# A change to a kernel

A Trainium2 kernel in raw Bass for eight cores. Each change is traced through the code before it is run; then its result is given, and at the end why.

## The inputs

From the reference program:

~~~python
D_MODEL = 1024
BATCH = 8
SEQ = 4096
DEPTH = 1
EPS = 1e-6
N_MEM = 256
Q_BLOCK = 128
A_HEADS = 8
A_HEAD_DIM = 64
A_WIDTH = A_HEADS * A_HEAD_DIM
DILATED_BRANCHES = ((128, 1), (512, 4), (2048, 16))
B_HEADS = 4
B_NOPE = 128
B_ROPE = 64
B_V = 128
B_WIDTH = B_HEADS * B_V
Q_LORA = 384
KV_LORA = 256
ROPE_THETA = 10000.0
MIX_WIDTH = A_WIDTH + B_WIDTH
IN_SPLITS = (A_WIDTH, A_WIDTH, A_WIDTH, Q_LORA, KV_LORA, B_ROPE)
D_IN = sum(IN_SPLITS)
SPLIT_POINTS = tuple(sum(IN_SPLITS[:i + 1]) for i in range(len(IN_SPLITS) - 1))
M_HEADS = 4
M_HEAD_DIM = 128
M_WIDTH = M_HEADS * M_HEAD_DIM
D_FF = -(-8 * D_MODEL // (3 * 256)) * 256
def setup_inputs(seed: int = 0) -> dict:
    key = jax.random.key(seed)
    ks = jax.random.split(key, 24)
    def dense(k, fan_in, fan_out):
        return jax.random.normal(k, (DEPTH, fan_in, fan_out), jnp.float32) * fan_in ** -0.5
    def gain(k, n):
        return 1.0 + 0.02 * jax.random.normal(k, (DEPTH, n), jnp.float32)
    x = jax.random.normal(ks[0], (BATCH, SEQ, D_MODEL), jnp.float32)
    mem = jax.random.normal(ks[1], (BATCH, N_MEM, D_MODEL), jnp.float32)
    offset = jax.random.randint(ks[2], (BATCH, 1), 0, 1024, dtype=jnp.int32)
    positions = jnp.arange(SEQ, dtype=jnp.int32)[None, :] + offset
    return {
        'x': x,
        'mem': mem,
        'positions': positions,
        'norm_mix': gain(ks[3], D_MODEL),
        'w_in': dense(ks[4], D_MODEL, D_IN),
        'q_norm': gain(ks[5], Q_LORA),
        'w_q_up': dense(ks[6], Q_LORA, B_HEADS * (B_NOPE + B_ROPE)),
        'kv_norm': gain(ks[7], KV_LORA),
        'w_kv_up': dense(ks[8], KV_LORA, B_HEADS * (B_NOPE + B_V)),
        'gout_a': gain(ks[9], A_WIDTH),
        'gout_b': gain(ks[10], B_WIDTH),
        'w_out': dense(ks[11], MIX_WIDTH, D_MODEL),
        'norm_mem_q': gain(ks[12], D_MODEL),
        'norm_mem_kv': gain(ks[13], D_MODEL),
        'w_mq': dense(ks[14], D_MODEL, M_WIDTH),
        'w_mkv': dense(ks[15], D_MODEL, 2 * M_WIDTH),
        'w_mo': dense(ks[16], M_WIDTH, D_MODEL),
        'norm_ffn': gain(ks[17], D_MODEL),
        'w_gate': dense(ks[18], D_MODEL, D_FF),
        'w_up': dense(ks[19], D_MODEL, D_FF),
        'w_down': dense(ks[20], D_FF, D_MODEL),
        'norm_final': 1.0 + 0.02 * jax.random.normal(ks[21], (D_MODEL,), jnp.float32),
    }
~~~

## The kernel

This version passes the check below. Parts that the changes do not touch are left out, as marked.

~~~python
import numpy as np
import concourse.bass as bass
import concourse.mybir as mybir
from concourse.bass_utils import run_bass_kernel_spmd
F32 = mybir.dt.float32
BF16 = mybir.dt.bfloat16
I32 = mybir.dt.int32
U8 = mybir.dt.uint8
ALU = mybir.AluOpType
AF = mybir.ActivationFunctionType
S = 4096
D = 1024
NCORES = 8
EPS = 1e-6
NMEM = 256
DFF = 2816
DTSIZE = {F32: 4, BF16: 2, I32: 4, U8: 1}
PI = 3.141592653589793
A_SLOPES = [2.0 ** (-(i + 1)) for i in range(8)]
SC_B = 192.0 ** -0.5
SC_M = 128.0 ** -0.5
NTILE = 23
def blk512(b):
    return slice(b * 512, (b + 1) * 512)
def tokens(t, T):
    first = T // 2 + 16 * 128 * (T % 2)
    return t[first:first + 16 * 127 + 1:16, :]
def key_tokens(L, j):
    if L == 0:
        return [128 * j + 16 * i + r for r in range(16) for i in range(8)]
    if L == 1:
        return [4 * (128 * (j % 8) + 4 * i + s) + j // 8 for s in range(4) for i in range(32)]
    return [16 * (128 * (j % 2) + i) + j // 2 for i in range(128)]
def units(t, L, sq, u0, n):
    if L == 2:
        return t[:, sq * 256 + u0 * 64:sq * 256 + (u0 + n) * 64]
    if L == 1:
        return t.rearrange("p (s r i) -> p s r i", s=4, r=4)[:, :, sq, u0 * 16:(u0 + n) * 16].rearrange("p s (u i) -> p u s i", i=16)
    return t.rearrange("p (r i) -> p r i", r=16)[:, :, u0 * 4:(u0 + n) * 4].rearrange("p r (u i) -> p u r i", i=4)
def in_units(t, L):
    if L == 2:
        return t
    if L == 1:
        return t.rearrange("p (u s i) -> p u s i", s=4, i=16)
    return t.rearrange("p (u r i) -> p u r i", r=16, i=4)
def key_block(t, L, j):
    if L == 2:
        return t[:, j * 128:(j + 1) * 128]
    if L == 1:
        return t.rearrange("p (s j i) -> p s j i", s=4, j=32)[:, :, j, :]
    return t.rearrange("p (r j i) -> p r j i", r=16, j=32)[:, :, j, :]
def a_tables():
    groups, off = [], 0
    for L in range(3):
        nk, nu = (32, 8, 2)[L], (64, 16, 4)[L]
# ... lines 56 to 67 left out
    for L in range(3):
        nu = (64, 16, 4)[L]
# ... lines 70 to 88 left out
def build():
    nc = bass.Bass("TRN2", target_bir_lowering=False)
    def din(name, shape, dt=F32):
        return nc.dram_tensor(name, list(shape), dt, kind="ExternalInput").ap()
# ... lines 93 to 114 left out
    out = nc.dram_tensor("out", [S, D], F32, kind="ExternalOutput").ap()
    wg_bf = nc.dram_tensor("wg_bf", [128, 22, 8, 128], BF16).ap()
    wu_bf = nc.dram_tensor("wu_bf", [128, 22, 8, 128], BF16).ap()
    wd_bf = nc.dram_tensor("wd_bf", [128, 22, D], BF16).ap()
    q_d = nc.dram_tensor("q_d", [128, 4, S], BF16).ap()
    k_d = nc.dram_tensor("k_d", [128, 4, S], BF16).ap()
    v_d = nc.dram_tensor("v_d", [S, 512], BF16).ap()
    lat_d = nc.dram_tensor("lat_d", [128, 8, S], BF16).ap()
    oa_d = nc.dram_tensor("oa_d", [128, 4, S], BF16).ap()
    ob_d = nc.dram_tensor("ob_d", [128, 4, S], BF16).ap()
    cs_d = nc.dram_tensor("cs_d", [2, 64, S], F32).ap()
    NB = 207 * 1024
    arena = nc.alloc_sbuf_tensor("arena", [128, NB], U8)
    psum = nc.alloc_psum_tensor("psum", [128, 4096], F32)
    ps = [psum[:, i * 512:(i + 1) * 512] for i in range(8)]
    psT = [ps[i][:, :].bitcast(BF16).rearrange("p (a b) -> p a b", a=8) for i in range(8)]
    def view(off, shape, dtype):
        n = 1
        for s_ in shape[1:]:
            n *= s_
        nb = n * DTSIZE[dtype]
        assert off % 4 == 0 and off + nb <= NB, (off, nb)
        ap = arena[0:shape[0], off:off + nb].bitcast(dtype)
        if len(shape) == 3:
            ap = ap.rearrange("p (a b) -> p a b", a=shape[1])
        elif len(shape) == 4:
            ap = ap.rearrange("p (a b c) -> p a b c", a=shape[1], b=shape[2])
        return ap
    def bcast_row(t):
        return bass.AP(t.tensor, 0, [[0, 128], [1, t.shape[1]]])
    GROUPS, STEPS, NDIST = a_tables()
    DORDER = (2, 1, 0)
# ... lines 147 to 158 left out
    dist = view(8192, [128, NDIST], BF16)
# ... lines 160 to 179 left out
    TA_ = view(S1 + 49152, [128, 512], F32)
    TB_ = view(S1 + 51200, [128, 512], F32)
    acc = [view(51968, [128, 2, S], F32), view(155392, [128, 2, S], F32)]
    kL = {1: view(84736, [128, S], BF16), 0: view(147200, [128, S], BF16)}
    qT = [view(98048, [128, S], BF16), view(188160, [128, S], BF16)]
# ... lines 185 to 204 left out
    RAWB = (0, 1, 6, 7)
# ... lines 206 to 226 left out
    X = [view(98048, [128, 4, D], F32), view(122624, [128, 4, D], F32)]
# ... lines 228 to 233 left out
    TILES = ([("q", i) for i in range(4)] + [("k", i) for i in range(4)] + [("cq", i) for i in range(3)] + [("v", i) for i in range(4)]
             + [("ckv", i) for i in range(2)] + [("kr", i) for i in range(2)] + [("pe", i) for i in range(4)])
    COL0 = {"q": 0, "k": 512, "v": 1024, "cq": 1536, "ckv": 1920, "kr": 2176}
    def taken(R):
        b, (kind, i) = R // NTILE, TILES[R % NTILE]
        if kind in ("q", "k", "v"):
            return "tA" if i % 2 == 0 else "tD", 6 * b + {"q": 0, "k": 2, "v": 4}[kind] + i // 2 + 1
        if kind in ("cq", "ckv"):
            return "lsq", 5 * b + (i if kind == "cq" else 3 + i) + 1
        return "rpA" if i % 2 == 0 else "rpB", 3 * b + (0 if kind == "kr" else 1 + i // 2) + 1
    DISTS = [(L, g, blk, off) for L in range(3) for g in range(16) for blk, off in ((b_, GROUPS[L][g][2]) for b_ in GROUPS[L][g][0])]
    def dists_at(b, k):
        n = 14 if b >= 1 else 0
        return [(b - 1) * 14 + i for i in range(n) if i * NTILE // 14 == k and (b - 1) * 14 + i < len(DISTS)]
    SLOTS = []
# ... lines 249 to 255 left out
    SLOT_OF = {key: i for i, key in enumerate(SLOTS)}
    sems = {}
    def sem(name):
        if name not in sems:
            sems[name] = nc.alloc_semaphore(name)
        return sems[name]
    def sync(e):
# ... lines 263 to 270 left out
        def load_x(b):
            for tt in range(4):
                e.wait_ge(sem("xn"), 4 * (b - 1) + tt + 1)
                e.dma_start(out=xt[tt], in_=tokens(x, 4 * b + tt)).then_inc(sem("xt%d" % tt), 16)
        def load_cs(b):
            if b >= 1:
                e.wait_ge(sem("rope"), 3 * b)
            for h in range(2):
                e.dma_start(out=cs[h * 64:h * 64 + 64, :, :], in_=cs_d[:, :, blk512(b)].rearrange("t p n -> p t n")).then_inc(sem("cs%d" % h), 16)
        def load_qk(p):
            if p >= 2:
                e.wait_ge(sem("S"), 48 * (p - 1))
            e.dma_start(out=kT[p % 2], in_=k_d[:, p, :]).then_inc(sem("qkT%d" % (p % 2)), 16)
            e.dma_start(out=qT[p % 2], in_=q_d[:, p, :]).then_inc(sem("qkT%d" % (p % 2)), 16)
        def load_v(p, o):
            n, L = 3 * p + o, DORDER[o]
            if n >= 3:
                e.wait_ge(sem("bank"), 8 * (n - 2))
            A = (16, 4, 1)[L]
            src = v_d[:, p * 128:(p + 1) * 128].rearrange("(a j i) c -> a i j c", a=A, j=32)
            for a in range(A):
                w = 128 // A
                e.dma_start(out=Vt[L][a * w:(a + 1) * w, :, :], in_=src[a]).then_inc(sem("V%d" % L), 16)
# ... lines 294 to 333 left out
        def store_oa(p, c):
            e.wait_ge(sem("on"), 4 * p + c + 1)
            cc = slice(c * 1024, (c + 1) * 1024)
            e.dma_start(out=oa_d[:, p, cc], in_=oast[c]).then_inc(sem("oas%d" % c), 16)
# ... lines 338 to 343 left out
        e.wait_ge(sem("lss"), 40)
        load_qk(1)
        for p in range(4):
            if p == 3:
                e.wait_ge(sem("S"), 144)
                for b in range(4):
                    bs = slice(b * 1024, (b + 1) * 1024)
                    e.dma_start(out=ckvnT[:, :, bs], in_=lat_d[:, 3:5, bs]).then_inc(sem("lat%d" % b), 16)
            if p >= 1:
                store_oa(p - 1, 0)
            if p < 3:
                load_v(p + 1, 0)
            if p >= 1:
                store_oa(p - 1, 1)
                store_oa(p - 1, 2)
            if p < 3:
                load_v(p + 1, 1)
            if p >= 1:
                store_oa(p - 1, 3)
            if p < 3:
                load_v(p + 1, 2)
            if p < 2:
                load_qk(p + 2)
        for b in range(4):
            bs = slice(b * 1024, (b + 1) * 1024)
            e.dma_start(out=cqnT[:, :, bs], in_=lat_d[:, 0:3, bs]).then_inc(sem("lat%d" % b), 16)
        e.dma_start(out=kpeT, in_=lat_d[:, 5, :]).then_inc(sem("pel"), 16)
        e.wait_ge(sem("S"), 176)
        for p in range(2):
            e.dma_start(out=qpe[p], in_=lat_d[:, 6 + p, :]).then_inc(sem("pel"), 16)
        for c in range(4):
            store_oa(3, c)
        for c in range(4):
            e.wait_ge(sem("oas%d" % c), 64)
        for mt in range(2):
            e.dma_start(out=xm[mt], in_=mem[mt * 128:(mt + 1) * 128, :]).then_inc(sem("memx"), 16)
        e.dma_start(out=gkvb, in_=bcast_row(g_memkv)).then_inc(sem("gkvb"), 16)
        def load_x2(n, tt):
            if n >= 2:
                e.wait_ge(sem("st%d" % tt), 16 * (n - 1))
            e.dma_start(out=X[n % 2][:, tt, :], in_=tokens(x, 4 * n + tt)).then_inc(sem("xl%d" % (n % 2)), 16)
        def load_mix(n):
            if n >= 1:
                e.wait_ge(sem("o1"), 8 * n)
            e.dma_start(out=mix[:, 0:4, :], in_=oa_d[:, :, blk512(n)]).then_inc(sem("mix"), 16)
            e.dma_start(out=mix[:, 4:8, :], in_=ob_d[:, :, blk512(n)]).then_inc(sem("mix"), 16)
        def store(g, tt):
            e.wait_ge(sem("yf"), 4 * g + tt + 1)
            e.dma_start(out=tokens(out, 4 * g + tt), in_=X[g % 2][:, tt, :]).then_inc(sem("st%d" % tt), 16)
        for q in range(16):
            if q == 8:
                e.wait_ge(sem("mkv"), 6)
            if q == 10:
                e.wait_ge(sem("obs0"), 80)
                load_mix(0)
# ... lines 399 to 421 left out
                    if g + 1 < 8 and tt > 0:
                        load_x2(g + 1, tt - 1)
                if g + 1 < 8:
                    load_x2(g + 1, 3)
            if g + 2 < 8:
                load_mix(g + 2)
        for tt in range(4):
            store(7, tt)
        for tt in range(4):
            e.wait_ge(sem("st%d" % tt), 16 * 8)
    def gpsimd(e):
        for i, (a, n) in enumerate(((0, 256), (256, 256), (512, 512), (1536, 640), (2176, 256), (1024, 512))):
            e.dma_start(out=wi[:, :, a:a + n], in_=w_in[:, :, a:a + n]).then_inc(sem("wi%d" % i), 16)
        for hp in range(2):
            e.dma_start(out=wpe[:, :, hp * 256:(hp + 1) * 256], in_=w_qup[:, :, hp * 512 + 256:hp * 512 + 512]).then_inc(sem("wpe"), 16)
        for p in range(4):
            e.wait_ge(sem("qkT%d" % (p % 2)), 32 * (p // 2 + 1))
            if p >= 1:
                e.wait_ge(sem("S"), 48 * (p - 1) + 32)
            else:
                e.wait_ge(sem("pj"), 8 * NTILE)
            e.tensor_copy(out=kL[1].rearrange("p (j s i) -> p j s i", s=4, i=32), in_=kT[p % 2].rearrange("p (s j i) -> p j s i", s=4, j=32)).then_inc(sem("kL1"), 1)
            if p >= 1:
                e.wait_ge(sem("S"), 48 * p)
            else:
                e.wait_ge(sem("dabs"), len(DISTS))
            e.tensor_copy(out=kL[0].rearrange("p (j r i) -> p j r i", r=16, i=8), in_=kT[p % 2].rearrange("p (r j i) -> p j r i", r=16, j=32)).then_inc(sem("kL0"), 1)
        e.wait_ge(sem("S"), 176)
        for hp in range(2):
            e.dma_start(out=wq[hp], in_=w_qup[:, :, hp * 512:hp * 512 + 256]).then_inc(sem("wup"), 16)
            e.dma_start(out=wkv[hp], in_=w_kvup[:, :, hp * 512:(hp + 1) * 512]).then_inc(sem("wup"), 16)
        e.wait_ge(sem("S"), 192)
        e.dma_start(out=wmkv, in_=w_mkv).then_inc(sem("wmkv"), 16)
        e.wait_ge(sem("gkvb"), 16)
        for dst, src in ((wg_bf, w_gate), (wu_bf, w_up)):
            e.dma_start(out=dst.rearrange("p j c f -> (p j) (c f)"), in_=src.rearrange("p j c f -> (p j) (c f)")).then_inc(sem("wbf"), 16)
        e.dma_start(out=wd_bf.rearrange("p j f -> (p j) f"), in_=w_down.rearrange("p j f -> (p j) f")).then_inc(sem("wbf"), 16)
        e.wait_ge(sem("mkv"), 6)
        e.dma_start(out=wmq, in_=w_mq).then_inc(sem("wm"), 16)
        e.dma_start(out=wmo, in_=w_mo).then_inc(sem("wm"), 16)
        for c in range(8):
            e.wait_ge(sem("wof"), 16 * (c + 1))
            e.tensor_scalar(out=wo[:, c, :], in0=wof, scalar1=gc[:, 5 + c:6 + c], scalar2=None, op0=ALU.mult).then_inc(sem("wog"), 1)
        e.wait_ge(sem("wbf"), 48)
        for J in range(176):
            if J >= 3:
                e.wait_ge(sem("up"), J - 2)
            e.dma_start(out=wgu[J % 3][:, 0, :, :], in_=wg_bf[:, J % 22, :, :]).then_inc(sem("wgu%d" % (J % 3)), 16)
            e.dma_start(out=wgu[J % 3][:, 1, :, :], in_=wu_bf[:, J % 22, :, :]).then_inc(sem("wgu%d" % (J % 3)), 16)
    def tensor(e):
        def transposes(t):
            e.wait_ge(sem("xn"), t + 1)
            if t >= 2:
                e.wait_ge(sem("hT"), t - 1)
            for c in range(8):
                ins = e.transpose(out=psT[t % 2][:, c, :], in_=xn[t % 4][:, c * 128:(c + 1) * 128], identity=ident)
            ins.then_inc(sem("xtr"), 1)
        def sums(b, i):
            li, first, last = (0, 0, 2) if i < 3 else (1, 3, 4)
            e.wait_ge(sem("lsq"), 5 * b + i + 1)
            if b == 0 and i == 0:
                e.wait_ge(sem("const"), 2)
            if i == first and b >= 1:
                e.wait_ge(sem("lln"), 2 * (b - 1) + li + 1)
            e.matmul(out=ps[6 + li], lhsT=ones, rhs=sqs[(5 * b + i) % 2], start=(i == first), stop=(i == last)).then_inc(sem("lss"), 1)
# ... lines 487 to 489 left out
        for b in range(8):
            e.wait_ge(sem("hT"), 4 * b + 4)
            for k, (kind, i) in enumerate(TILES):
                R = NTILE * b + k
# ... lines 494 to 504 left out
                        ins = e.matmul(out=bank, lhsT=wpe[:, c, i * 128:(i + 1) * 128], rhs=lst[b % 2][:, c, :], start=(c == 0), stop=(c == 2))
                elif kind == "v":
                    for c in range(8):
                        ins = e.matmul(out=bank, lhsT=hT[b % 2][:, c, i * 128:(i + 1) * 128], rhs=wi[:, c, 1024:1536], start=(c == 0), stop=(c == 7))
                else:
                    c0 = COL0[kind] + i * 128
                    for c in range(8):
                        ins = e.matmul(out=bank, lhsT=wi[:, c, c0:c0 + 128], rhs=hT[b % 2][:, c, :], start=(c == 0), stop=(c == 7))
                ins.then_inc(sem("pj"), 1)
                if k in (9, 10, 11, 16, 17):
                    sums(b, (9, 10, 11, 16, 17).index(k))
                if b < 7 and k in (12, 14, 16, 18):
                    transposes(4 * (b + 1) + (k - 12) // 2)
        e.wait_ge(sem("dmk"), 1)
        e.wait_ge(sem("hT"), 32)
        def scores(p, o, g):
            G, L = 48 * p + 16 * o + g, DORDER[o]
            blocks, n, off = GROUPS[L][g]
            if G >= 2:
                e.wait_ge(sem("P"), G - 1)
            elif G == 1:
                for R in (8 * NTILE - 4, 8 * NTILE - 3):
                    e.wait_ge(sem(taken(R)[0]), taken(R)[1])
            if o == 0 and g == 0:
                e.wait_ge(sem("qkT%d" % (p % 2)), 32 * (p // 2 + 1))
            if L < 2 and g == 0:
                e.wait_ge(sem("kL%d" % L), p + 1)
            for hh in range(2):
                e.matmul(out=ps[2 * (G % 2) + hh][:, 0:n], lhsT=negsl[:, 2 * p + hh, :], rhs=dist[:, off:off + n], start=True, stop=False,
                         skip_group_check=True)
            for j, sq, u0, nu, m0, col in blocks:
                for hh in range(2):
                    rows = slice(hh * 64, hh * 64 + 64)
                    ins = e.matmul(out=in_units(ps[2 * (G % 2) + hh][:, col:col + 64 * nu], L), lhsT=(kT[p % 2] if L == 2 else kL[L])[rows, j * 128:(j + 1) * 128],
                                   rhs=units(qT[p % 2][rows, :], L, sq, u0, nu), start=False, stop=True, skip_group_check=True)
            ins.then_inc(sem("S"), 1)
        def products(p, o, g):
            G, L = 48 * p + 16 * o + g, DORDER[o]
            e.wait_ge(sem("P"), G + 1)
            if g == 0:
                e.wait_ge(sem("V%d" % L), 16 * (16, 4, 1)[L] * (p + 1))
            for gg, j, col, n, bank, bcol, first, last in STEPS[L][g]:
                N = 24 * p + 8 * o + bank
                if first and N >= 2:
                    e.wait_ge(sem("ev"), N - 1)
                elif first and N == 0:
                    for R in (8 * NTILE - 2, 8 * NTILE - 1):
                        e.wait_ge(sem(taken(R)[0]), taken(R)[1])
                elif first:
                    e.wait_ge(sem("lln"), 16)
                P_ = Pt[(48 * p + 16 * o + gg) % 3]
                for hh in range(2):
                    e.matmul(out=ps[4 + 2 * (N % 2)][hh * 64:hh * 64 + 64, bcol:bcol + n], lhsT=Vt[L][:, j, hh * 64:hh * 64 + 64],
                             rhs=P_[:, hh, col:col + n], start=first, stop=last, skip_group_check=True)
                for hh in range(2):
                    ins = e.matmul(out=ps[5 + 2 * (N % 2)][hh * 64:hh * 64 + 64, bcol:bcol + n], lhsT=ones[:, 0:64],
                                   rhs=P_[:, hh, col:col + n], start=first, stop=last, skip_group_check=True)
                if last:
                    ins.then_inc(sem("bank"), 1)
        order = [(p, o, g) for p in range(4) for o in range(3) for g in range(16)]
        for i, at in enumerate(order):
            scores(*at)
# ... lines 567 to 570 left out
        def up(dst_bank, w, c0, lat, nch, cs):
            for c in range(nch):
                ins = e.matmul(out=ps[dst_bank], lhsT=w[:, c, c0:c0 + 128], rhs=lat[:, c, cs], start=(c == 0), stop=(c == nch - 1))
            return ins
        def bank_of(k):
            if k >= 4:
                e.wait_ge(sem("eA" if k % 2 == 0 else "eD"), (k - 4) // 2 + 1)
            elif k == 2:
                e.wait_ge(sem("ev"), 96)
            if k == 50:
                e.wait_ge(sem("nc5"), 8)
            return RAWB[k % 4]
        def values(hp, qb):
            nonlocal ne
            for half in range(2):
                b = bank_of(ne)
                for tt in range(2):
                    t0 = qb * 512 + (half * 2 + tt) * 128
                    for c in range(2):
                        ins = e.matmul(out=ps[b][:, tt * 256:(tt + 1) * 256], lhsT=ckvnT[:, c, t0:t0 + 128], rhs=wkv[hp][:, c, 256:512],
                                       start=(c == 0), stop=(c == 1))
                ins.then_inc(sem("uq"), 1)
                ne += 1
        def slot_free(i):
            if i >= 3:
                e.wait_ge(sem("P5"), i - 2)
        def S5(q, kt0):
            hp, cs = q // 8, blk512(q % 8)
            for kt in (kt0, kt0 + 1):
                sl = SLOT_OF[q, kt]
                slot_free(sl)
                for i in range(2):
                    e.matmul(out=ps[2 * (sl % 3) + i], lhsT=kn[i][:, kt * 128:(kt + 1) * 128], rhs=qn[i][:, cs], start=True, stop=False)
            for kt in (kt0, kt0 + 1):
                sl = SLOT_OF[q, kt]
                for i in range(2):
                    rows = slice(i * 64, i * 64 + 64)
                    ins = e.matmul(out=ps[2 * (sl % 3) + i], lhsT=kpeT[rows, kt * 128:(kt + 1) * 128], rhs=qpe[hp][rows, cs], start=False, stop=True)
                ins.then_inc(sem("S5"), 1)
        def D5(q):
            sl = SLOT_OF[q, None]
            slot_free(sl)
            e.wait_ge(sem("ah"), q + 1)
            b0 = 2 * (sl % 3) if q < 15 else 0
            for i in range(2):
                ins = e.matmul(out=ps[b0 + i], lhsT=ones32, rhs=accH[:, i * 512:(i + 1) * 512], start=True, stop=True)
            ins.then_inc(sem("den5"), 1)
        def PV5(q, kt0):
            G = q * 16 + kt0 // 2
            if kt0 == 0 and q >= 1:
                e.wait_ge(sem("nc5"), q)
            for t in range(2):
                kt = kt0 + t
                e.wait_ge(sem("P5"), SLOT_OF[q, kt] + 1)
                for i in range(2):
                    ins = e.matmul(out=ps[6 + i], lhsT=vtok[:, kt, i * 128:(i + 1) * 128], rhs=PT5[G % 3][:, t, i * 512:(i + 1) * 512],
                                   start=(kt == 0), stop=(kt == 31))
            ins.then_inc(sem("PV5"), 1)
# ... lines 629 to 672 left out
            e.wait_ge(sem("pel"), 48)
# ... lines 674 to 681 left out
        def mix_sums(n, c):
# ... lines 683 to 689 left out
            for tt in range(4):
                col = 2 * tt + c // 4
                ins = e.matmul(out=ps[3][:, col:col + 1], lhsT=sqm[c % 2][:, tt * 128:(tt + 1) * 128], rhs=ones[:, 0:1],
                               start=(c == 0 and tt == 0), stop=(c == 7), skip_group_check=True)
            ins.then_inc(sem("mss"), 1)
        def front(n, k):
# ... lines 696 to 735 left out
            if 30 <= k < 34:
# ... lines 737 to 741 left out
                for mc in range(2):
                    ins = e.matmul(out=ps[4 + 2 * (h % 2) + mc], lhsT=mkkT[:, h, mc * 128:(mc + 1) * 128], rhs=mqT[:, h, :], start=True, stop=True)
                ins.then_inc(sem("S6"), 1)
            if 35 <= k < 39:
# ... lines 746 to 750 left out
                for hp in range(2):
                    for i in range(2):
                        for mc in range(2):
                            ins = e.matmul(out=ps[4 + 2 * (tt % 2) + hp][:, i * 130:i * 130 + 129],
                                           lhsT=PT6[:, 2 * hp + i, mc * 512 + tt * 128:mc * 512 + tt * 128 + 128], rhs=mvv[:, mc, 2 * hp + i, 0:129],
                                           start=(i == 0 and mc == 0), stop=(mc == 1), skip_group_check=True)
                ins.then_inc(sem("PV6"), 1)
            if 40 <= k < 42:
# ... lines 759 to 791 left out
        def ffn(g, k):
# ... lines 793 to 802 left out
            elif k < 44:
# ... lines 804 to 809 left out
                ins.then_inc(sem("up"), 1)
            else:
                q, part = (k - 44) // 2, k % 2
                tt, half = q // 2, q % 2
# ... lines 814 to 834 left out
    def scalar(e):
        def rms1(b):
            col = slice(4 * (b % 2), 4 * (b % 2) + 4)
            e.wait_ge(sem("ss"), 4 * b + 4)
            e.activation(out=small[:, col], in_=small[:, col], func=AF.Ln, bias=EPS, scale=1.0 / D).then_inc(sem("rl"), 1)
            e.wait_ge(sem("rl"), b + 1)
            e.activation(out=small[:, col], in_=small[:, col], func=AF.Exp, scale=-0.5).then_inc(sem("rs"), 1)
        def hT_out(t):
            b = t // 4
            e.wait_ge(sem("xtr"), t + 1)
            if t == 4:
                e.wait_ge(sem("const"), 11)
            e.copy(out=hT[b % 2][:, :, t % 4 * 128:(t % 4 + 1) * 128], in_=psT[t % 2]).then_inc(sem("hT"), 1)
        def stage_free(name, b):
            if b >= 2:
                e.wait_ge(sem("%s%d" % (name, b % 2)), 16 * (b // 2))
        def dabs(n):
            L, g, (j, sq, u0, nu, m0, col), off = DISTS[n]
            if n == 0:
                e.wait_ge(sem("const"), 14)
                e.wait_ge(sem("csd"), 256)
            c = slice(off + col, off + col + 64 * nu)
            e.activation(out=in_units(dist[:, c], L), in_=units(posq, L, sq, u0, nu), func=AF.Abs,
                         bias=negposk[:, L * 32 + j:L * 32 + j + 1], scale=1.0).then_inc(sem("dabs"), 1)
        def latent_rstd(b, li):
            e.wait_ge(sem("lss"), 5 * b + (3, 5)[li])
            if 2 * b + li >= 1:
                e.wait_ge(sem("lat"), 5 * b + (0, 3)[li])
            e.activation(out=rstd1, in_=ps[6 + li], func=AF.Ln, bias=EPS, scale=1.0 / (384, 256)[li]).then_inc(sem("lln"), 1)
            e.wait_ge(sem("lln"), 2 * b + li + 1)
            e.activation(out=rstd1, in_=rstd1, func=AF.Exp, scale=-0.5).then_inc(sem("lrs"), 1)
        def sine(k):
            e.wait_ge(sem("ang"), (9, 9, 18)[k])
            if k == 1:
                e.wait_ge(sem("trig"), 1)
            e.activation(out=ang[(3, 2, 4)[k]], in_=ang[(2, 2, 4)[k]], func=AF.Sin, scale=(-1.0, 1.0, 1.0)[k]).then_inc(sem("trig"), 1)
# ... lines 871 to 873 left out
        for b in range(8):
            for k, (kind, i) in enumerate(TILES):
                R = NTILE * b + k
                bank = ps[2 + R % 4]
                if kind in ("q", "k", "v") and i % 2 == 0:
                    if i == 0:
                        stage_free(kind + "st", b)
                    e.wait_ge(sem("pj"), R + 1)
                    e.copy(out={"q": qst, "k": kst, "v": vst}[kind][b % 2][:, i, :], in_=bank).then_inc(sem("tA"), 1)
                if kind in ("cq", "ckv"):
                    n = 5 * b + (i if kind == "cq" else 3 + i)
                    if k == 8:
                        stage_free("lst", b)
                    e.wait_ge(sem("pj"), R + 1)
                    e.copy(out=lst[b % 2][:, n - 5 * b, :], in_=bank).then_inc(sem("lcp"), 1)
                    if n >= 2:
                        e.wait_ge(sem("lss"), n - 1)
                    e.activation(out=sqs[n % 2], in_=bank, func=AF.Square).then_inc(sem("lsq"), 1)
                if k in (11, 18):
                    latent_rstd(b, 0 if k == 11 else 1)
                if b < 7 and k == 5:
                    rms1(b + 1)
                if b < 7 and k in (13, 15, 17, 19):
                    hT_out(4 * (b + 1) + (k - 13) // 2)
                if b == 0 and k in (6, 7, 8):
                    sine(k - 6)
                for n in dists_at(b, k):
                    dabs(n)
        def exps(p, o, g):
            G = 48 * p + 16 * o + g
            n = GROUPS[DORDER[o]][g][1]
            e.wait_ge(sem("S"), G + 1)
            e.activation(out=Pt[G % 3][:, :, 0:n], in_=psum[:, 1024 * (G % 2):1024 * (G % 2) + 1024].rearrange("p (h c) -> p h c", h=2)[:, :, 0:n],
                         func=AF.Exp, scale=0.125).then_inc(sem("P"), 1)
        def log_of_sums(p, c):
            F = 4 * p + c
            if c == 0:
                e.wait_ge(sem("ev"), 24 * (p + 1))
            if F >= 1:
                e.wait_ge(sem("on"), F)
            e.activation(out=recA, in_=acc[p % 2][:, 1, c * 1024:(c + 1) * 1024], func=AF.Ln).then_inc(sem("ln"), 1)
        def reciprocals_a(p, c):
            e.wait_ge(sem("ln"), 4 * p + c + 1)
            e.activation(out=recA, in_=recA, func=AF.Exp, scale=-1.0).then_inc(sem("rec"), 1)
        for p in range(4):
            for o in range(3):
                for g in range(16):
                    exps(p, o, g)
                    i = 16 * o + g
                    if p > 0 and i in (2, 8, 14, 20):
                        log_of_sums(p - 1, (i - 2) // 6)
                    if p > 0 and i in (4, 10, 16, 22):
                        reciprocals_a(p - 1, (i - 4) // 6)
        def out_of_bank(k, dst, src):
            e.wait_ge(sem("uq"), k + 1)
            e.copy(out=dst, in_=src).then_inc(sem("eA"), 1)
        def numerators(q):
            e.wait_ge(sem("PV5"), 16 * (q + 1))
            if q >= 1:
                e.wait_ge(sem("ob"), q)
            e.copy(out=num5, in_=psum[:, 3072:4096]).then_inc(sem("nc5"), 1)
        def reciprocals(q):
            sl = SLOT_OF[q, None]
            c0 = 1024 * (sl % 3) if q < 15 else 0
            e.wait_ge(sem("den5"), q + 1)
            if q >= 1:
                e.wait_ge(sem("ob"), q)
            e.activation(out=rec5, in_=psum[:, c0:c0 + 1024], func=AF.Ln).then_inc(sem("P5"), 1)
            e.wait_ge(sem("P5"), sl + 1)
            e.activation(out=rec5, in_=rec5, func=AF.Exp, scale=-1.0).then_inc(sem("rec5"), 1)
        for hp in range(2):
# ... lines 945 to 961 left out
            if hp == 0:
                e.wait_ge(sem("on"), 16)
            else:
                for mt in range(2):
                    e.wait_ge(sem("mtr"), mt + 1)
                    e.copy(out=mkT[:, :, mt * 128:(mt + 1) * 128], in_=psT[4 + mt]).then_inc(sem("mkT"), 1)
            for q in range(hp * 8, hp * 8 + 8):
                for kt in range(32):
                    if kt == 6 and q % 8 > 0:
                        reciprocals(q - 1)
                    G = q * 16 + kt // 2
# ... lines 973 to 980 left out
                if hp == 0 and q == 5:
                    e.wait_ge(sem("msum"), 2)
                    e.activation(out=small[:, 8:10], in_=small[:, 8:10], func=AF.Ln, bias=EPS, scale=1.0 / D).then_inc(sem("mrl"), 1)
                    e.wait_ge(sem("mrl"), 1)
                    e.activation(out=small[:, 8:10], in_=small[:, 8:10], func=AF.Exp, scale=-0.5).then_inc(sem("mrs"), 1)
            numerators(hp * 8 + 7)
        nsq = 0
        def square(src, col):
            nonlocal nsq
            if nsq >= 1:
                e.wait_ge(sem("sq"), nsq)
            e.activation(out=junk2, in_=src, func=AF.Square, accum_out=small[:, col:col + 1]).then_inc(sem("sq"), 1)
            nsq += 1
        def roots(col, n, name):
            e.wait_ge(sem("sq"), nsq)
            e.activation(out=small[:, col:col + n], in_=small[:, col:col + n], func=AF.Sqrt, bias=EPS, scale=1.0 / D).then_inc(sem(name), 1)
        def mix_square(n, c):
            e.wait_ge(sem("mix"), 32 * (n + 1))
            if 8 * n + c >= 2:
                e.wait_ge(sem("mss"), 8 * n + c - 1)
            e.activation(out=sqm[c % 2], in_=mix[:, c, :], func=AF.Square).then_inc(sem("msq"), 1)
        def mix_roots(n):
            e.wait_ge(sem("mss"), 8 * n + 8)
            e.activation(out=small[:, 32 * (n % 2):32 * (n % 2) + 8], in_=ps[3][:, 0:8], func=AF.Sqrt, bias=EPS, scale=1.0 / 512).then_inc(sem("rtm"), 1)
        def final_root(g, tt):
            e.wait_ge(sem("y2"), 8 * g + 2 * tt + 2)
            square(X[g % 2][:, tt, :], 32 * (g % 2) + 16 + tt)
            roots(32 * (g % 2) + 16 + tt, 1, "rtf")
# ... lines 1009 to 1050 left out
        for g in range(-1, 8):
            for k in range(60):
# ... lines 1053 to 1057 left out
                if g >= 0 and k < 44 and k % 2 == 0:
                    J = 22 * g + k // 2
# ... lines 1060 to 1068 left out
    def vector(e):
        def c0(ins):
            ins.then_inc(sem("const"), 1)
        def square_sums(t):
            col = t % 8
            e.wait_ge(sem("xt%d" % (t % 4)), 16 * (t // 4 + 1))
            if t >= 4:
                e.wait_ge(sem("xtr"), t - 3)
                e.wait_ge(sem("xn"), t - 3)
            if t >= 8:
                e.wait_ge(sem("rs"), t // 4 - 1)
            e.scalar_tensor_tensor(out=xn[t % 4], in0=xt[t % 4], scalar=1.0, in1=xt[t % 4], op0=ALU.mult, op1=ALU.mult,
                                   accum_out=small[:, col:col + 1]).then_inc(sem("ss"), 1)
        def normed(t):
            col = t % 8
            e.wait_ge(sem("rs"), t // 4 + 1)
            e.wait_ge(sem("ss"), t + 1)
            if t == 0:
                e.wait_ge(sem("gmix"), 16)
            e.scalar_tensor_tensor(out=xn[t % 4], in0=xt[t % 4], scalar=small[:, col:col + 1], in1=gmix, op0=ALU.mult, op1=ALU.mult).then_inc(sem("xn"), 1)
        def dmask(n):
            L, g, (j, sq, u0, nu, m0, col), off = DISTS[n]
            c = slice(off + col, off + col + 64 * nu)
            e.wait_ge(sem("dabs"), n + 1)
            ins = e.tensor_tensor(out=dist[:, c], in0=dist[:, c], in1=maskb[:, L, m0 * 64:(m0 + nu) * 64], op=ALU.max)
            if n == len(DISTS) - 1:
                ins.then_inc(sem("dmk"), 1)
        nstep = 0
        def step(ins):
            nonlocal nstep
            nstep += 1
            ins.then_inc(sem("ang"), 1)
            e.wait_ge(sem("ang"), nstep)
        def angles(k):
            A, B_ = ang[2 + 2 * (k % 2)], ang[3 + 2 * (k % 2)]
            if k // 2 == 0:
                if k == 0:
                    e.wait_ge(sem("posc"), 16)
                    e.wait_ge(sem("gc"), 16)
                step(e.tensor_scalar(out=A, in0=angp, scalar1=gc[:, 13:14], scalar2=0.0 if k == 0 else PI / 2, op0=ALU.mult, op1=ALU.add))
                step(e.tensor_scalar(out=angi, in0=A, scalar1=1.0 / (2 * PI), scalar2=None, op0=ALU.mult))
                step(e.tensor_copy(out=B_, in_=angi))
            elif k // 2 == 1:
                step(e.scalar_tensor_tensor(out=A, in0=B_, scalar=-2 * PI, in1=A, op0=ALU.mult, op1=ALU.add))
                step(e.tensor_scalar(out=B_, in0=A, scalar1=PI, scalar2=-2 * PI, op0=ALU.is_gt, op1=ALU.mult))
                step(e.tensor_tensor(out=A, in0=A, in1=B_, op=ALU.add))
            else:
                step(e.tensor_scalar(out=B_, in0=A, scalar1=-PI, scalar2=2 * PI, op0=ALU.is_lt, op1=ALU.mult))
                step(e.tensor_tensor(out=A, in0=A, in1=B_, op=ALU.add))
                step(e.tensor_scalar(out=A, in0=A, scalar1=3.14159, scalar2=-3.14159, op0=ALU.min, op1=ALU.max))
        def rotate(b, n, R, dst):
            N = 3 * b + n
# ... lines 1121 to 1125 left out
            e.wait_ge(sem("pj"), R + 1)
            e.tensor_tensor(out=TA_, in0=ps[2 + R % 4], in1=cs[:, 0, :], op=ALU.mult).then_inc(sem("rpA"), 1)
            e.wait_ge(sem("pj"), R + 2)
            e.tensor_tensor(out=TB_, in0=ps[2 + (R + 1) % 4], in1=cs[:, 1, :], op=ALU.mult).then_inc(sem("rpB"), 1)
            e.wait_ge(sem("rpA"), N + 1)
            e.wait_ge(sem("rpB"), N + 1)
            e.tensor_tensor(out=dst, in0=TA_, in1=TB_, op=ALU.add).then_inc(sem("rope"), 1)
        def latent(b, i):
            li = 0 if i < 3 else 1
            e.wait_ge(sem("lrs"), 2 * b + li + 1)
            e.wait_ge(sem("lcp"), 5 * b + i + 1)
            e.scalar_tensor_tensor(out=lst[b % 2][:, i, :], in0=lst[b % 2][:, i, :], scalar=gc[:, i:i + 1], in1=rstd1,
                                   op0=ALU.mult, op1=ALU.mult).then_inc(sem("lat"), 1)
        e.wait_ge(sem("cst"), 16)
        c0(e.tensor_copy(out=ident, in_=cst_s[:, 0:128]))
# ... lines 1141 to 1144 left out
        for h in range(8):
            c0(e.tensor_scalar(out=negsl[:, h, :], in0=cst_s[:, 0:128], scalar1=-8.0 * A_SLOPES[h], scalar2=None, op0=ALU.mult))
        for t in range(4):
            normed(t)
        late = []
        for b in range(8):
            for k, (kind, i) in enumerate(TILES):
                R = NTILE * b + k
# ... lines 1153 to 1166 left out
                if b == 0 and k == 21:
# ... lines 1168 to 1170 left out
                    e.wait_ge(sem("const"), 12)
                    c0(e.tensor_scalar(out=negposk, in0=poskf, scalar1=-1.0, scalar2=None, op0=ALU.mult))
                if k == 12:
                    for i_ in range(3):
                        latent(b, i_)
                if k == 18:
                    rotate(b, 0, R - 1, lst[b % 2][:, 5, :])
                    for i_ in (3, 4):
                        latent(b, i_)
                if k in (20, 22):
                    rotate(b, (k - 18) // 2, R - 1, lst[b % 2][:, 5 + (k - 18) // 2, :])
        def take_bank(p, o, bank):
            N, L = 24 * p + 8 * o + bank, DORDER[o]
            nu = (64, 16, 4)[L]
            e.wait_ge(sem("bank"), N + 1)
            if bank == 0 and o > 0:
                e.wait_ge(sem("ev"), N)
            for w in range(2):
                src = ps[4 + 2 * (N % 2) + w]
                if L == 2:
                    dst = acc[p % 2][:, w, bank * 512:(bank + 1) * 512]
                else:
                    dst = units(acc[p % 2][:, w, :], L, bank * 8 // nu, bank * 8 % nu, 8)
                    src = in_units(src, L)
                if o == 0:
                    ins = e.tensor_copy(out=dst, in_=src)
                else:
                    ins = e.tensor_tensor(out=dst, in0=dst, in1=src, op=ALU.add)
            ins.then_inc(sem("ev"), 1)
        def merged(p, c):
            e.wait_ge(sem("rec"), 4 * p + c + 1)
            if p >= 1:
                e.wait_ge(sem("oas%d" % c), 16 * p)
            e.tensor_tensor(out=oast[c], in0=acc[p % 2][:, 0, c * 1024:(c + 1) * 1024], in1=recA,
                            op=ALU.mult).then_inc(sem("on"), 1)
        for p in range(4):
            for o in range(3):
                for bank in range(8):
                    i = 8 * o + bank
                    if p >= 2 and i == 0:
                        e.wait_ge(sem("on"), 4 * (p - 1))
                    if p == 1 and i == 0:
                        for n in ("qst", "kst", "vst"):
                            for i_ in range(2):
                                e.wait_ge(sem("%s%d" % (n, i_)), 64)
                        e.wait_ge(sem("lst0"), 64)
                    take_bank(p, o, bank)
                    if p > 0 and i in (2, 5, 8, 11):
                        merged(p - 1, (i - 2) // 3)
        def out_of_bank(k, dst, src):
            e.wait_ge(sem("uq"), k + 1)
            e.tensor_copy(out=dst, in_=src).then_inc(sem("eD"), 1)
        def normalise(q):
            e.wait_ge(sem("rec5"), q + 1)
            e.wait_ge(sem("nc5"), q + 1)
            if q >= 2:
                e.wait_ge(sem("obs%d" % (q % 2)), 16 * (q // 2))
            elif q == 0:
                e.wait_ge(sem("oas3"), 64)
            e.tensor_tensor(out=obst[q % 2], in0=num5.rearrange("p (a b) -> p a b", a=2),
                            in1=rec5.rearrange("p (a b) -> p a b", a=2), op=ALU.mult).then_inc(sem("ob"), 1)
        def memory_sums():
            e.wait_ge(sem("memx"), 32)
            for mt in range(2):
                if mt == 1:
                    e.wait_ge(sem("msum"), 1)
                e.scalar_tensor_tensor(out=junkm, in0=xm[mt], scalar=1.0, in1=xm[mt], op0=ALU.mult, op1=ALU.mult,
                                       accum_out=small[:, 8 + mt:9 + mt]).then_inc(sem("msum"), 1)
        def memory_norm():
            e.wait_ge(sem("mrs"), 1)
            e.wait_ge(sem("gkvb"), 16)
            for mt in range(2):
                e.scalar_tensor_tensor(out=xnm[mt], in0=xm[mt], scalar=small[:, 8 + mt:9 + mt], in1=gkvb, op0=ALU.mult, op1=ALU.mult).then_inc(sem("mxn"), 1)
        for hp in range(2):
            for qb in range(8):
# ... lines 1246 to 1257 left out
            if hp == 0:
                e.memset(ones32, 1.0)
                e.memset(mvv[:, :, :, 128:129], 1.0)
                e.wait_ge(sem("on"), 16)
            else:
                for h in range(4):
                    e.wait_ge(sem("mk"), h + 1)
# ... lines 1265 to 1268 left out
            for q in range(hp * 8, hp * 8 + 8):
                for g in range(16):
                    G = q * 16 + g
                    e.wait_ge(sem("P5"), SLOT_OF[q, 2 * g + 1] + 1)
                    if g == 0:
                        if q >= 1:
                            e.wait_ge(sem("ah"), q)
                        e.tensor_copy(out=accD, in_=PT5[G % 3].rearrange("p a b -> p (a b)")).then_inc(sem("ad"), 1)
                    else:
                        e.wait_ge(sem("ad"), G)
                        e.tensor_tensor(out=accD, in0=accD, in1=PT5[G % 3].rearrange("p a b -> p (a b)"), op=ALU.add).then_inc(sem("ad"), 1)
                    if g == 5 and q % 8 > 0:
                        normalise(q - 1)
# ... lines 1282 to 1286 left out
                if q >= 1:
                    e.wait_ge(sem("den5"), q)
                e.tensor_tensor(out=accH, in0=accD[:, 0:1024], in1=accD[:, 1024:2048], op=ALU.add).then_inc(sem("ah"), 1)
        def inverse(name, count, col, width, done):
            e.wait_ge(sem(name), count)
            e.reciprocal(out=small[:, col:col + width], in_=small[:, col:col + width]).then_inc(sem(done), 1)
            e.wait_ge(sem(done), count)
        def normed(n, i, tt, col, gain):
            e.scalar_tensor_tensor(out=xn2[tt], in0=X[n % 2][:, tt, :], scalar=small[:, col + tt:col + tt + 1], in1=gain,
                                   op0=ALU.mult, op1=ALU.mult).then_inc(sem("pre"), 1)
        def front(n, k):
            b = 32 * (n % 2)
            if k == 1:
                inverse("rtm", n + 1, b, 8, "rcm")
            if 9 <= k < 17:
                tt, w = (k - 9) // 2, (k - 9) % 2
                e.wait_ge(sem("o1"), 8 * n + 2 * tt + w + 1)
                if w == 0:
                    e.wait_ge(sem("xl%d" % (n % 2)), 64 * (n // 2 + 1))
                else:
                    e.wait_ge(sem("r1"), 8 * n + 2 * tt + 1)
                e.scalar_tensor_tensor(out=X[n % 2][:, tt, :], in0=psum[:, 2048 + 1024 * w:3072 + 1024 * w], scalar=small[:, b + 2 * tt + w:b + 2 * tt + w + 1],
                                       in1=X[n % 2][:, tt, :], op0=ALU.mult, op1=ALU.add).then_inc(sem("r1"), 1)
            if n == 0 and k == 17:
                normalise(15)
# ... lines 1312 to 1319 left out
            if 36 <= k < 40:
                tt = k - 36
                N = 4 * n + tt
# ... lines 1323 to 1329 left out
                for hp in range(2):
                    src = ps[4 + 2 * (tt % 2) + hp]
                    e.wait_ge(sem("rco"), 2 * N + hp + 1)
                    for i in range(2):
                        c0 = b + 20 + 4 * (tt % 2) + 2 * hp + i
                        ins = e.tensor_scalar(out=motok[:, tt, (2 * hp + i) * 128:(2 * hp + i + 1) * 128], in0=src[:, i * 130:i * 130 + 128],
                                              scalar1=small[:, c0:c0 + 1], scalar2=None, op0=ALU.mult)
                ins.then_inc(sem("mo"), 1)
            if k in (44, 45, 47, 48):
                tt = (44, 45, 47, 48).index(k)
                base = (4, 0, 4, 0)[tt] * 512
                e.wait_ge(sem("o2"), 4 * n + tt + 1)
                e.tensor_tensor(out=X[n % 2][:, tt, :], in0=psum[:, base:base + 1024], in1=X[n % 2][:, tt, :], op=ALU.add).then_inc(sem("r2"), 1)
            if 51 <= k < 55:
                if k == 51:
# ... lines 1345 to 1350 left out
        def down_out(g, q):
            tt, half = q // 2, q % 2
            e.wait_ge(sem("dn"), 8 * g + q + 1)
            e.tensor_tensor(out=X[g % 2][:, tt, blk512(half)], in0=ps[6 + q % 2], in1=X[g % 2][:, tt, blk512(half)], op=ALU.add).then_inc(sem("y2"), 1)
        def final(g, tt):
            col = 32 * (g % 2) + 16
            inverse("rtf", 4 * g + tt + 1, col + tt, 1, "rcf")
            e.wait_ge(sem("y2"), 8 * g + 2 * tt + 2)
            e.scalar_tensor_tensor(out=X[g % 2][:, tt, :], in0=X[g % 2][:, tt, :], scalar=small[:, col + tt:col + tt + 1], in1=gfi,
                                   op0=ALU.mult, op1=ALU.mult).then_inc(sem("yf"), 1)
        for g in range(-1, 8):
            for k in range(60):
                if g >= 0 and k < 44:
                    J = 22 * g + k // 2
                    b2 = k // 2 % 2
                    if k % 2 == 0:
                        e.wait_ge(sem("th"), J + 1)
                        e.scalar_tensor_tensor(out=th[J % 2], in0=th[J % 2], scalar=1.0, in1=ps[b2], op0=ALU.add, op1=ALU.mult).then_inc(sem("gt"), 1)
                    else:
                        e.wait_ge(sem("up"), J + 1)
                        e.wait_ge(sem("gt"), J + 1)
                        if k == 1 and g >= 1:
                            e.wait_ge(sem("dn"), 8 * g)
                        elif k == 1:
                            for i_ in range(2):
                                e.wait_ge(sem("obs%d" % i_), 128)
                        e.scalar_tensor_tensor(out=actT[k // 2], in0=th[J % 2], scalar=0.5, in1=ps[2 + b2], op0=ALU.mult, op1=ALU.mult).then_inc(sem("h1"), 1)
                if g >= 0 and k >= 46 and k % 2 == 0:
                    down_out(g, (k - 46) // 2)
# ... lines 1380 to 1395 left out
def make_consts():
    c = np.zeros((128, 1024), np.float32)
    c[:, 0:128] = np.eye(128, dtype=np.float32)
    for L in range(3):
        d = (1, 4, 16)[L]
        key = np.array([(t - key_tokens(L, 0)[0]) // d for t in key_tokens(L, 0)])
        order = ([16 * i + r for r in range(16) for i in range(4)], [4 * i + s for s in range(4) for i in range(16)], list(range(64)))[L]
        query = np.array([64 * u - 64 + w for u in range(4) for w in order])
        c[:, 128 + L * 256:384 + L * 256] = np.where(np.abs(query[None, :] - key[:, None]) <= 64, 0.0, 1.0e6)
    return c
def prep_inputs(inputs):
# ... lines 1407 to 1427 left out
    gcols[:, 13] = np.tile(inv_freq, 4)
# ... lines 1429 to 1455 left out
_CACHE = {}
def kernel(**inputs):
    in_maps = prep_inputs(inputs)
    if 'nc' not in _CACHE:
        _CACHE['nc'] = build()
    res = run_bass_kernel_spmd(_CACHE['nc'], in_maps, core_ids=list(range(NCORES)))
    return np.stack([np.asarray(r['out'], dtype=np.float32) for r in res.results], axis=0)
~~~

## The check

Each version is built for the chip and then run in the instruction-level simulator with its race detector on. The run must end, and the outputs must be finite and agree with the reference within bounds. A version can fail by a data race, a semaphore race, a deadlock, NaN or inf, wrong values, a read of memory that it has not written, or a refusal by the build. The simulator fills memory that was never written with NaN and refuses most reads of bytes that still belong to an earlier tile.

## Change 1, to the kernel above

~~~diff
--- before.py
+++ after.py
@@ -368,7 +368,7 @@
             bs = slice(b * 1024, (b + 1) * 1024)
             e.dma_start(out=cqnT[:, :, bs], in_=lat_d[:, 0:3, bs]).then_inc(sem("lat%d" % b), 16)
         e.dma_start(out=kpeT, in_=lat_d[:, 5, :]).then_inc(sem("pel"), 16)
-        e.wait_ge(sem("S"), 176)
+        e.wait_ge(sem("P"), 176)
         for p in range(2):
             e.dma_start(out=qpe[p], in_=lat_d[:, 6 + p, :]).then_inc(sem("pel"), 16)
         for c in range(4):
@@ -446,11 +446,11 @@
             else:
                 e.wait_ge(sem("dabs"), len(DISTS))
             e.tensor_copy(out=kL[0].rearrange("p (j r i) -> p j r i", r=16, i=8), in_=kT[p % 2].rearrange("p (r j i) -> p j r i", r=16, j=32)).then_inc(sem("kL0"), 1)
-        e.wait_ge(sem("S"), 176)
+        e.wait_ge(sem("P"), 176)
         for hp in range(2):
             e.dma_start(out=wq[hp], in_=w_qup[:, :, hp * 512:hp * 512 + 256]).then_inc(sem("wup"), 16)
             e.dma_start(out=wkv[hp], in_=w_kvup[:, :, hp * 512:(hp + 1) * 512]).then_inc(sem("wup"), 16)
-        e.wait_ge(sem("S"), 192)
+        e.wait_ge(sem("P"), 192)
         e.dma_start(out=wmkv, in_=w_mkv).then_inc(sem("wmkv"), 16)
         e.wait_ge(sem("gkvb"), 16)
         for dst, src in ((wg_bf, w_gate), (wu_bf, w_up)):
@@ -529,14 +529,15 @@
                 e.wait_ge(sem("qkT%d" % (p % 2)), 32 * (p // 2 + 1))
             if L < 2 and g == 0:
                 e.wait_ge(sem("kL%d" % L), p + 1)
-            for hh in range(2):
+            for hh in range(2 - G % 2):
                 e.matmul(out=ps[2 * (G % 2) + hh][:, 0:n], lhsT=negsl[:, 2 * p + hh, :], rhs=dist[:, off:off + n], start=True, stop=False,
                          skip_group_check=True)
             for j, sq, u0, nu, m0, col in blocks:
                 for hh in range(2):
                     rows = slice(hh * 64, hh * 64 + 64)
                     ins = e.matmul(out=in_units(ps[2 * (G % 2) + hh][:, col:col + 64 * nu], L), lhsT=(kT[p % 2] if L == 2 else kL[L])[rows, j * 128:(j + 1) * 128],
-                                   rhs=units(qT[p % 2][rows, :], L, sq, u0, nu), start=False, stop=True, skip_group_check=True)
+                                   rhs=units(qT[p % 2][rows, :], L, sq, u0, nu), start=(G % 2 == 1 and hh == 1 and col == 0), stop=True,
+                                   skip_group_check=True)
             ins.then_inc(sem("S"), 1)
         def products(p, o, g):
             G, L = 48 * p + 16 * o + g, DORDER[o]
@@ -902,6 +903,8 @@
         def exps(p, o, g):
             G = 48 * p + 16 * o + g
             n = GROUPS[DORDER[o]][g][1]
+            if G % 2 == 1:
+                e.wait_ge(sem("bias"), G // 2 + 1)
             e.wait_ge(sem("S"), G + 1)
             e.activation(out=Pt[G % 3][:, :, 0:n], in_=psum[:, 1024 * (G % 2):1024 * (G % 2) + 1024].rearrange("p (h c) -> p h c", h=2)[:, :, 0:n],
                          func=AF.Exp, scale=0.125).then_inc(sem("P"), 1)
@@ -1197,6 +1200,12 @@
                 else:
                     ins = e.tensor_tensor(out=dst, in0=dst, in1=src, op=ALU.add)
             ins.then_inc(sem("ev"), 1)
+        def distances(p, o, g):
+            G = 48 * p + 16 * o + g
+            blocks, n, off = GROUPS[DORDER[o]][g]
+            e.wait_ge(sem("S"), G + 1)
+            e.scalar_tensor_tensor(out=ps[3][:, 0:n], in0=dist[:, off:off + n], scalar=-8.0 * A_SLOPES[2 * p + 1], in1=ps[3][:, 0:n],
+                                   op0=ALU.mult, op1=ALU.add).then_inc(sem("bias"), 1)
         def merged(p, c):
             e.wait_ge(sem("rec"), 4 * p + c + 1)
             if p >= 1:
@@ -1214,6 +1223,10 @@
                             for i_ in range(2):
                                 e.wait_ge(sem("%s%d" % (n, i_)), 64)
                         e.wait_ge(sem("lst0"), 64)
+                    N = 24 * p + i
+                    for m in ((0, 1) if N == 0 else (N + 1,)):
+                        if m < 96:
+                            distances(m // 24, m % 24 // 8, 2 * (m % 8) + 1)
                     take_bank(p, o, bank)
                     if p > 0 and i in (2, 5, 8, 11):
                         merged(p - 1, (i - 2) // 3)
~~~

### Trace

1. The diff, hunk by hunk.
- Sync: the wait before the `qpe` loads becomes `P` ≥ 176 instead of `S` ≥ 176.
- Gpsimd: the wait before `wq`/`wkv` becomes `P` ≥ 176, and the one before `wmkv` becomes `P` ≥ 192.
- Tensor `scores`: for odd G the `negsl` matmul runs for hh=0 only. The hh=1 score matmuls into `ps[3]` take `start=True` where `col == 0`.
- Scalar `exps`: odd G also waits for `bias` ≥ G//2+1.
- Vector: new `distances` does `ps[3] = dist * (-8*slope) + ps[3]` and increments `bias`.
- Vector loop: `distances` is called before each `take_bank`.

2. The moved waits. Does anything now reuse `dist` while Vector still reads it? The last L=1 group is G=175 (p=3, o=1, g=15). Of the reads for G=175, `S` ≥ 176 would only cover tensor reads, while `distances` for G=175 runs after `S` reaches 176. `P` = 176 needs exp 175, which waited `bias` ≥ 88, and increment 88 is m=87, G=175. So `P` ≥ 176 covers every reader through 175. `P` ≥ 192 needs `bias` ≥ 96, all of them. The layouts of `qpe`, `wq` and `cqnT` are in left-out lines; the printed waits on `S` that stay (48(p-1), 144) guard `kT`/`qT` and the `ckvnT` load. At `S` ≥ 144 all of p=3 is still to come, with `dist` of every L needed, so the passing code could not have given its L=2 part away there. Nor can the part be taken by the `cqnT` load, whose last preceding wait is `on` ≥ 12: `merged(2,3)` comes at i=11 of p=3, in the midst of L=1, and 24576 bytes would not fit in the L=2 part. That part is 96 units × 64 × 2 = 12288 bytes if each 128-key block meets four 64-query units less the ends. The same count gives 21888 columns, 43776 bytes, and 8192 + 43776 = 51968, where `acc[0]` begins. Scalar writers after the attention loop follow exp 191, hence `bias` 96.

3. Tensor, written bits. With no `negsl` matmul on `ps[3]`, what do the score matmuls do? The block with `col == 0` has `start=True`, which by the Trainium skill's PSUM page clears the bits of the whole 2 KiB bank over the quadrants written; M is 128, so all four. Other blocks find clear bits and overwrite. Block columns are disjoint, since each is a separate slice `off + col` of `dist`, filled by its own `dabs`. Together they likely cover 0:n, since the `negsl` matmul read `dist[:, off:off+n]` and only those slices are written by `dabs`. So one block has col 0. That it is first in `blocks` is set in `a_tables`, left out; a running column offset fits its use. If it came second, an earlier block would add onto stale data. Nothing printed shows that, and the remainder rests on the natural order. hh=0 on the same G goes to `ps[2]`, another bank, with its `negsl` matmul still starting it.

4. The vector operands. `in0` is bf16 in SBUF, `in1` fp32 PSUM, `out` fp32 PSUM: one PSUM tensor input, and a 4-byte write, both allowed by the PSUM page. n ≤ 512 stays in bank 3. The scalar is `-8.0 * A_SLOPES[2 * p + 1]`, the same constant from which `negsl[:, 2p+1]` was built on an identity; slopes are powers of two, so the bf16 copy was exact. Same partition, same column, same sum. The value is the old one up to rounding.

5. Is `dist` ordered for the new reader? `dmask` on Vector wrote it, and queue order is no visibility fence by the VectorE page. `distances` waits `S` ≥ G+1; tensor had waited `dmk` ≥ 1, which the last `dmask` increments. The chain dmask, `dmk`, `S`, `distances` closes it.

6. `ps[3]` ordering and bank collisions, G=1, 3, 191. Vector touches it after `S` ≥ G+1, so tensor's writes are done. `exps(G)` waits `bias`, so Scalar reads later. `scores(G+2)` waits `P` ≥ G+1, so after that exp. Meanwhile `scores(G+1)` writes banks 0 and 1, exps of even G read 0 and 1, and products use 4 to 7. For G=1, `taken(180)` and `taken(181)` cover banks 2 and 3 from the projections (180 mod 4 = 0, 181 mod 4 = 1). No two engines meet in bank 3.

7. Index mapping. m gives p=m//24, o=m%24//8, g=2(m%8)+1, so G=2m+1; `bias` after it is m+1 = G//2+1. At N=0, m=0 and 1 run; then m=N+1; N=95 gives 96, skipped. Total 96 for 96 odd groups, in order.

8. Deadlock, the main risk: Vector now blocks on `S` before `take_bank`. At iteration N it needs `scores(2N+3)`, which needs `P` ≥ 2N+2, exp 2N+1, bias m=N. That was issued in iteration N-1 (or at N=0, just before). Can tensor stall earlier on `ev`? Queue order puts only products up to 2N+2 before `scores(2N+3)`. In L=0, key block j meets units 2j-1 to 2j+2, so bank N+1 first opens no earlier than block 4N+3, group 2N+1, needing `ev` ≥ N, done in iteration N-1. Bank N+2 opens no earlier than block 4N+7, group 2N+3, too late to matter. The lag between scores and products is in left-out lines 567 to 570; any lag from 0 to 2 keeps this.

9. Then `take_bank(N)` needs bank N closed, at block 4N+4, group 2N+2, an even exp following exp 2N+1, biased already. Even closure at 2N+3 would be served, since m=N+1 precedes `take_bank(N)`. The extra lead of one is what would make a closure at 2N+3 work.

10. Boundaries. N=23 calls m=24, G=49: `scores(48)` needs `qkT1`, loaded before the loop, and `P` ≥ 47. For p=3, `load_qk(3)` follows `load_v(2,2)` with `bank` ≥ 48, far back. N=7 calls m=8, G=17: `kL1` waits only `pj` and `qkT0`. No wait comes back to the pending `take_bank`.

11. `merged` and Scalar's logs. `merged(p-1,c)` at i=2+3c needs exps through local group 4+6c, odd ones through 3+6c, m local 1+3c; issued through 3+3c. `log_of_sums` c=0 at local group 2 waits `ev` ≥ 24p, while Vector at N=24p-1 waits only `scores(48p+1)`, needing exp 48p-1. For c ≥ 1 it waits `on` from `merged` at i=3c-1, needing `scores` 6c+1 and bank closure at 6c at the latest, both before Scalar's stop at 2+6c. No cycle.

12. Semaphores: `bias` is incremented by Vector alone, `P` by Scalar alone in order, so no wait is met by mixed increments.

13. Weighing: no fault follows from the printed lines. The riskiest access is Vector's in-place write of `ps[3]`, closed by `e.wait_ge(sem("bias"), G // 2 + 1)` with the `P` wait in `scores`. What remains open is block order in `a_tables`, which would give wrong values. The forecast is that the version passes.

Verdict before the run: it passes the check (chance of passing: 90 in 100).

### Result

The version passed the check. It also gave the right result on a Trainium2 chip.

## Why change 1 passed

A near version failed with a data race:

~~~text
RaceCondition: Single-core race (core 0)
READ(arena) without proper synchronization with prior op WRITE(arena) that updates pel to 32, but this READ only waited on pel >= 0. The prior op is SDMA packets on HWDGE queue of SP (qSPDynamicHW) engines 0,1,2,3,4,5,6,7,8,9,10,11,12,13,14,15 (#215 on engine 0).
Prior Instruction I-405 :  SP DMACopy out=[dt.bfloat16@arena_set+17408:[[105984, 128], [1, 4096]]] in=[dt.bfloat16@lat_d_set+24576:[[32768, 128], [1, 4096]]] queue=qSPDynamicHW mode=Copy oob_is_err=True cce_op=AluOpType.bypass single_packet=False ant_dge_precooked=True  update:S[pel]+=16
[cut]
~~~

From that version to this one:

~~~diff
--- before.py
+++ after.py
@@ -369,5 +369,5 @@
             e.dma_start(out=cqnT[:, :, bs], in_=lat_d[:, 0:3, bs]).then_inc(sem("lat%d" % b), 16)
         e.dma_start(out=kpeT, in_=lat_d[:, 5, :]).then_inc(sem("pel"), 16)
-        e.wait_ge(sem("S"), 176)
+        e.wait_ge(sem("P"), 176)
         for p in range(2):
             e.dma_start(out=qpe[p], in_=lat_d[:, 6 + p, :]).then_inc(sem("pel"), 16)
@@ -447,9 +447,9 @@
                 e.wait_ge(sem("dabs"), len(DISTS))
             e.tensor_copy(out=kL[0].rearrange("p (j r i) -> p j r i", r=16, i=8), in_=kT[p % 2].rearrange("p (r j i) -> p j r i", r=16, j=32)).then_inc(sem("kL0"), 1)
-        e.wait_ge(sem("S"), 176)
+        e.wait_ge(sem("P"), 176)
         for hp in range(2):
             e.dma_start(out=wq[hp], in_=w_qup[:, :, hp * 512:hp * 512 + 256]).then_inc(sem("wup"), 16)
             e.dma_start(out=wkv[hp], in_=w_kvup[:, :, hp * 512:(hp + 1) * 512]).then_inc(sem("wup"), 16)
-        e.wait_ge(sem("S"), 192)
+        e.wait_ge(sem("P"), 192)
         e.dma_start(out=wmkv, in_=w_mkv).then_inc(sem("wmkv"), 16)
         e.wait_ge(sem("gkvb"), 16)
~~~

The change gives `dist` a second reader. For odd G, Vector's `distances` reads `dist[:, off:off + n]` after `e.wait_ge(sem("S"), G + 1)`, so a count on `S` no longer shows that `dist` is free.

The place that broke in the near version is the SP load of `qpe`. There it waited only for `S` ≥ 176: Tensor has finished group 175, and Vector may only then begin reading that group's distances. I-405 is that load: its source offset 24576 = 6 × 4096 is `lat_d[:, 6, :]`. Its target, 17408 bf16 elements, is bytes 34816 to 43008, inside `dist`, which starts at 8192 and by the trace's count ends at 51968. The message does not name the reader. Of what the repaired wait adds, exp 175 and the `bias` count of 88 behind it, only `distances` for G=175 reads `dist`. Earlier ones are ordered, because `scores(175)` waited for `P` ≥ 174, hence exp 173 and `bias` 87.

`e.wait_ge(sem("P"), 176)` closes it: exp 175 waits for `bias` ≥ 88, the increment on that read. The gpsimd waits are moved by the same reasoning, but the message shows only the SP load.

The rule comes from the code and the message: a wait that frees a buffer must follow all its readers. The check passed, and separately a chip run gave the right result.

The trace in hindsight. Step 2 decided it: "`S` ≥ 176 would only cover tensor reads", with exp 175, `bias` 88 and m=87 all correct on recount. Its list "the printed waits on `S` that stay (48(p-1), 144)" is incomplete: gpsimd also keeps `48 * (p - 1) + 32` and `48 * p`, which guard `kL`. It tested `cqnT` but not `kpeT`, loaded behind the same `on` wait.

Step 3 rested on the block order in the left-out `a_tables`, and step 8 on the left-out lag and worked only L=0. The pass settles these for this version. The closing step ranked `ps[3]` as riskiest; the near version's run shows the reuse of `dist`'s bytes was the place that broke.

To carry over. When work moves to another engine that now reads a shared table, recheck each wait that frees that table's bytes for reuse. A count raised by the old reader does not cover a read by the new one that the old reader's engine had not waited for, but one raised by an instruction that waited for both does.
